# A change to a kernel

A Trainium2 kernel in raw Bass. Each change is traced through the code before it is run; then its result is given, and at the end why.

## The inputs

From the reference program:

~~~python
D_MODEL = 1024
BATCH = 1
SEQ = 2048
DEPTH = 1
MIX_WIDTH = D_MODEL
SSM_WIDTH = MIX_WIDTH // 2
CONV_WIDTH = MIX_WIDTH - SSM_WIDTH
SSM_GROUP = 16
SSM_N_GROUPS = SSM_WIDTH // SSM_GROUP
SSM_STATE = 64
CONV_HEAD_DIM = 64
CONV_N_HEADS = CONV_WIDTH // CONV_HEAD_DIM
CONV_K = 3
DT_MIN = 0.001
DT_MAX = 0.1
EPS = 1e-6
IN_COLS = 2 * SSM_WIDTH + 4 * CONV_WIDTH
GRID_W = 64
CTX_LEN = 256
D_MIX = D_MODEL
F_WIDTH = D_MIX // 4
N_FGROUPS = 4
FGROUP_DIM = F_WIDTH // N_FGROUPS
SSD_WIDTH = D_MIX - F_WIDTH
SSD_HEAD_DIM = 64
SSD_HEADS = SSD_WIDTH // SSD_HEAD_DIM
SSD_GROUPS = 4
HEADS_PER_GROUP = SSD_HEADS // SSD_GROUPS
D_STATE = 128
BC_WIDTH = SSD_GROUPS * D_STATE
CONV_DIM = SSD_WIDTH + 2 * BC_WIDTH
D_CONV = 7
CHUNK = 128
XBC_OFF = F_WIDTH + SSD_WIDTH
IN_WIDTH = XBC_OFF + CONV_DIM + 2 * SSD_HEADS
D_FF = -(-8 * D_MODEL // (3 * 256)) * 256
N_MOD = 6
_drawn_inputs = setup_inputs
def setup_inputs(seed=0):
    out = dict(first_inputs(seed))
    for name, value in second_inputs(seed + 1).items():
        if name != "x":
            out[name + "_2"] = value
    return out
def setup_inputs(seed=0):
    import zlib
    import numpy as np
    out = dict(_drawn_inputs(seed))
    spreads = {}
    factors = {'norm_gain': 2.893,
     'ssm_a_re': 64.0,
     'ssm_a_im': 41.312,
     'ssm_log_dt': 42.488,
     'ssm_b_re': 57.32,
     'ssm_b_im': 58.176,
     'ssm_c_re': 57.928,
     'ssm_c_im': 58.424,
     'ssm_d': 3.008,
     'b_glu': 187.088,
     'ctx_2': 43.432,
     'b_ada_2': 3.463,
     'conv_b_2': 8.0,
     'd_skip_2': 5.24,
     'c_ctx_2': 4.621}
    for name, (base, spread) in spreads.items():
        noise = np.random.default_rng([zlib.crc32(name.encode()), seed]).standard_normal(out[name].shape)
        drawn = base * np.exp(spread * noise) if base else spread * noise
        out[name] = __import__('jax').numpy.asarray(drawn.astype(out[name].dtype))
    for name, factor in factors.items():
        out[name] = (out[name] * factor).astype(out[name].dtype)
    return out
~~~

## The kernel

This version passes the check below. Parts that the changes do not touch are left out, as marked.

~~~python
from contextlib import ExitStack
import math
import numpy as np
# ... lines 4 to 9 stand in the diff
D = 1024
KD = D // P
L = 2048
LC = 256
LT = L + LC
TILES = L // P
NB = 512
LB = L // NB
EPS = 1e-6
# ... lines 19 to 23 left out
QP = G1 // 2
HALF = NC8 // P
SB = 16
NSB = NC8 // SB
# ... lines 28 to 30 left out
HEADS, HD, SG, ST = 12, 64, 4, 128
HR = HEADS // SG
CONV_DIM = SW + 2 * SG * ST
XT_ = CONV_DIM // P
KC = 7
ROWLEN = 64
XBC = FW + SW
NCH = L // P
CCH = LC // P
FF = 2816
FT = FF // P
class Mem:
    def __init__(self, nc, stage):
# ... lines 44 to 49 stand in the diff
        self.sems.append(self.nc.alloc_semaphore(f"{self.stage}_{name}"))
        return self.sems[-1]
    def block(self):
        return self.stack.enter_context(self.nc.Block())
    def __enter__(self):
        self.stack.__enter__()
        return self
    def __exit__(self, *e):
        self.stack.__exit__(*e)
# ... lines 59 to 61 left out
def over(ap, shape):
    return ap.broadcast_to(list(shape))
def columns(vec, tiles):
    return vec.rearrange("(k p) -> p k", p=P)
def every_partition(vec, n=P):
    return vec.partition_broadcast(n)
def make_constants(nc, ident, ones):
    with Mem(nc, "const") as m:
        zeroed, made = m.sem("zeroed"), m.sem("made")
        block = m.block()
        @block.gpsimd
        def _(pool):
            nc.gpsimd.memset(ident[:, :], 0.0).then_inc(zeroed, 1)
            nc.gpsimd.memset(ones[:, :], 1.0).then_inc(made, 1)
            pool.wait_ge(zeroed, 1)
            nc.gpsimd.affine_select(out=ident[:, :], in_=ident[:, :], compare_op=ALU.not_equal, fill=1.0,
                                    base=0, pattern=[[-1, P]], channel_multiplier=1).then_inc(made, 1)
            pool.wait_ge(made, 2)
def norm_to_columns(nc, stage, src, tiles, dst, col0, ident, gain, modulation=None):
    with Mem(nc, stage) as m:
        x = m.sb("x", P, 2, D)
        xn = m.sb("xn", P, 2, D)
        junk = m.sb("junk", P, D)
        stat = m.sb("stat", P, 2, 4)
# ... lines 86 to 88 left out
        eps = m.sb("eps", P, 1)
        ps = [m.ps(f"ps{i}", P, KD, P) for i in range(2)]
        vec = m.sem("vec")
        loaded = [m.sem(f"loaded{i}") for i in range(2)]
        squared, rooted, inverted, scaled = m.sem("squared"), m.sem("rooted"), m.sem("inverted"), m.sem("scaled")
        turned, placed, mul_done = m.sem("turned"), m.sem("placed"), m.sem("mul_done")
        ab, eps_set = m.sem("ab"), m.sem("eps_set")
        block = m.block()
# ... lines 97 to 121 left out
        def _(dve):
# ... lines 123 to 130 left out
            with dve.Fori(0, tiles // 2) as i:
                for j in range(2):
# ... lines 133 to 138 left out
                    to = dst[:, :, bass.ds(col0 + (2 * i + j) * P, P)]
# ... lines 140 to 146 left out
        def _(pe):
            with pe.Fori(0, tiles // 2) as i:
                for j in range(2):
                    pe.wait_ge(scaled, 2 * i + j + 3)
                    pe.wait_ge(placed, 2 * i + j + 1)
                    for k in range(KD):
                        t = nc.tensor.transpose(ps[j][:, k, :], xn[:, j, k * P:(k + 1) * P], ident[:, :])
                    t.then_inc(turned, 1)
def short_convolution(nc, xn, w_in, conv_w, out_t):
    with Mem(nc, "sc") as m:
# ... lines 157 to 164 left out
        loaded = [m.sem(f"loaded{i}") for i in range(2)]
        stored, free = m.sem("stored"), m.sem("free")
        proj, h_out, z_out, drained, step, whole = (m.sem(n) for n in ("proj", "h_out", "z_out", "drained", "step", "whole"))
        block = m.block()
        H, B, C, Z = range(4)
# ... lines 170 to 240 left out
        def _(pool):
            pool.sem_inc(free, 2)
            with pool.Fori(0, CW // P // 2) as i:
                for b in range(2):
                    pool.wait_ge(whole, 2 * i + b + 1)
                    pool.dma_start(out_t[bass.ds(SSM_W // P + 2 * i + b, 1), :, :].rearrange("k p l -> p (k l)"),
                                   y[:, b, :]).then_inc(stored, 16)
                    pool.wait_ge(stored, 16 * (2 * i + b) + 16)
                    pool.sem_inc(free, 1)
def silu_projection(nc, stage, xn, w, tiles, out_t):
    with Mem(nc, stage) as m:
        wt = m.sb("wt", P, 2, KD, P)
        sg = m.sb("sg", P, 2, NB)
        y = m.sb("y", P, 2, L)
        ps = [m.ps(f"ps{i}", P, NB) for i in range(2)]
        loaded = [m.sem(f"loaded{i}") for i in range(2)]
        stored, free = m.sem("stored"), m.sem("free")
        proj, gated, done = m.sem("proj"), m.sem("gated"), m.sem("done")
        block = m.block()
        wv = w.rearrange("(k p) c -> p k c", p=P)
        @block.sync
        def _(sp):
            with sp.Fori(0, tiles // 2) as i:
                for b in range(2):
                    sp.wait_ge(proj, (2 * i + b + 1) * LB)
                    sp.dma_start(wt[:, b, :, :], wv[:, :, bass.ds((2 * i + b) * P, P)]).then_inc(loaded[b], 16)
# ... lines 267 to 279 left out
        def _(act):
            nc.scalar.preload_act_table(ACT.Sigmoid)
            with act.Fori(0, tiles // 2) as i:
                for b in range(2):
                    for n in range(LB):
                        t = (2 * i + b) * LB + n
                        act.wait_ge(proj, t + 2 * LB + 1)
                        act.wait_ge(done, t + 1)
                        nc.scalar.activation(sg[:, n % 2, :], ps[n % 2][:, :], ACT.Sigmoid).then_inc(gated, 1)
        @block.vector
        def _(dve):
            dve.sem_inc(done, 2)
            with dve.Fori(0, tiles // 2) as i:
                for b in range(2):
                    dve.wait_ge(free, 2 * i + b + 1)
                    for n in range(LB):
                        dve.wait_ge(gated, (2 * i + b) * LB + n + 1)
                        nc.vector.tensor_tensor(y[:, b, n * NB:(n + 1) * NB], ps[n % 2][:, :], sg[:, n % 2, :], ALU.mult)\
                          .then_inc(done, 1)
        @block.gpsimd
        def _(pool):
            pool.sem_inc(free, 2)
            with pool.Fori(0, tiles // 2) as i:
                for b in range(2):
                    pool.wait_ge(done, (2 * i + b + 1) * LB + 2)
                    pool.dma_start(out_t[bass.ds(2 * i + b, 1), :, :].rearrange("k p l -> p (k l)"),
                                   y[:, b, :]).then_inc(stored, 16)
                    pool.wait_ge(stored, 16 * (2 * i + b) + 16)
                    pool.sem_inc(free, 1)
# ... lines 309 to 338 left out
        block = m.block()
# ... lines 340 to 366 left out
        def _(act):
            act.wait_ge(par, 96)
            nc.scalar.activation(sc[:, DT, :], dt[:, :], ACT.Exp).then_inc(act_done, 1)
            act.wait_ge(for_act, 1)
            nc.scalar.activation(sc[:, MAG, :], sc[:, X, :], ACT.Exp).then_inc(act_done, 1)
            act.wait_ge(for_act, 2)
            nc.scalar.activation(sc[:, SIN, :], sc[:, R, :], ACT.Sin).then_inc(act_done, 1)
            nc.scalar.activation(sc[:, COS, :], sc[:, N, :], ACT.Sin).then_inc(act_done, 1)
        @block.gpsimd
        def _(pool):
            nc.gpsimd.memset(kp[:, :, :], 0.0).then_inc(k_pad, 1)
# ... lines 378 to 525 left out
        loaded, cut, proj, kept, turned, placed = (m.sem(n) for n in ("loaded", "cut", "proj", "kept", "turned", "placed"))
        block = m.block()
        N = T8 // 2
        @block.sync
        def _(sp):
            sp.dma_start(w[:, :, :], w_u.rearrange("(k p) c -> p k c", p=P)).then_inc(loaded, 16)
# ... lines 532 to 584 left out
        made, kept, link, zero = (m.sem(n) for n in ("made", "kept", "link", "zero"))
        block = m.block()
        @block.tensor
        def _(pe):
            for r in range(QP):
                if r >= 4:
                    pe.wait_ge(kept, r - 3)
                for ri in range(2):
                    for g in range(2):
                        mm = nc.tensor.matmul(ps[r % 4][S1 * g:S1 * g + S1, ri, :], vw[:, ri, r, S1 * g:S1 * g + S1],
                                              uc[:, 2 * r + g, :], start=True, stop=True)
                mm.then_inc(made, 1)
        @block.scalar
        def _(act):
            for r in range(QP):
                act.wait_ge(made, r + 1)
                nc.scalar.activation(st[:, :, r, 1:NC8], ps[r % 4][:, :, 0:NC8 - 1], ACT.Copy).then_inc(kept, 1)
# ... lines 602 to 648 left out
        made, kept, turned, placed = (m.sem(n) for n in ("made", "kept", "turned", "placed"))
        block = m.block()
# ... lines 651 to 689 left out
        def _(dve):
            for half in range(HALF):
                to = yt[:, :, half * P * T8:(half + 1) * P * T8].rearrange("p t (c j) -> p t j c", j=T8)
                for j in range(T8):
                    dve.wait_ge(turned, half * T8 + j + 1)
                    nc.vector.tensor_copy(to[:, :, j, :], pst[j % 2][:, :, :]).then_inc(placed, 1)
def s5_gate(nc, yt, w_glu, b_glu, silu_z, out_t):
    KS = SSM_W // P
    with Mem(nc, "glu") as m:
        w = m.sb("w", P, KS, SSM_W)
        bias = m.sb("bias", P, KS)
        z = m.sb("z", P, 2, L)
        o = m.sb("o", P, 2, L)
        sg = m.sb("sg", P, 2, NB)
        ps = [m.ps(f"ps{i}", P, NB) for i in range(2)]
        loaded, biased = m.sem("loaded"), m.sem("biased")
        z_in = [m.sem(f"z_in{i}") for i in range(2)]
        stored = [m.sem(f"stored{i}") for i in range(2)]
        proj, gated, half_done, done = (m.sem(n) for n in ("proj", "gated", "half_done", "done"))
        block = m.block()
# ... lines 710 to 762 left out
        xr = m.sb("xr", P, 2, D)
        h = m.sb("h", P, 2, D)
        o = m.sb("o", P, 2, D)
        junk = m.sb("junk", P, D)
        stat = m.sb("stat", P, 2, 4)
        eps = m.sb("eps", P, 1)
        ps = [m.ps(f"ps{i}", P, D) for i in range(2)]
        w_in, eps_set = m.sem("w_in"), m.sem("eps_set")
        y_in = [m.sem(f"y_in{i}") for i in range(2)]
        x_in = [m.sem(f"x_in{i}") for i in range(2)]
        proj, added, squared, rooted, inverted, normed, stored, free = (
            m.sem(n) for n in ("proj", "added", "squared", "rooted", "inverted", "normed", "stored", "free"))
        block = m.block()
        rows_in = x.rearrange("(t p) d -> t p d", p=P)
        rows_out = x2.rearrange("(t p) d -> t p d", p=P)
# ... lines 778 to 839 left out
def modulations(nc, c, c_ctx, w_ada, b_ada, mod):
    NM = 6 * D
# ... lines 842 to 844 left out
        sg = m.sb("sg", P, KD, 2)
        row = m.sb("row", 2, NM)
        bias = m.sb("bias", 2, NM)
        ps = [m.ps(f"ps{i}", 2, NB) for i in range(2)]
        c_in, b_in, gated, ready = (m.sem(n) for n in ("c_in", "b_in", "gated", "ready"))
        loaded = [m.sem(f"loaded{i}") for i in range(2)]
        proj, added, stored = m.sem("proj"), m.sem("added"), m.sem("stored")
        block = m.block()
# ... lines 853 to 866 left out
        def _(act):
            act.wait_ge(c_in, 32)
            nc.scalar.activation(sg[:, :, :], cc[:, :, :], ACT.Sigmoid).then_inc(gated, 1)
# ... lines 870 to 895 left out
        bias = m.sb("bias", P, XT_)
        rows, half = L // ROWLEN, KC // 2
# ... lines 898 to 903 left out
        blocks = [(n * NB, NB) for n in range(LB)] + [(L, LC)]
        ps = [m.ps(f"ps{n}", P, NB) for n in range(len(blocks))]
        taps_in, padded = m.sem("taps_in"), m.sem("padded")
        loaded = [m.sem(f"loaded{i}") for i in range(2)]
        proj, kept, tap, silu, stored, free = (m.sem(n) for n in ("proj", "kept", "tap", "silu", "stored", "free"))
        block = m.block()
# ... lines 910 to 912 left out
        def _(sp):
            sp.dma_start(taps[:, :, :], conv_w.rearrange("(t p) k -> p t k", p=P)).then_inc(taps_in, 16)
            sp.dma_start(bias[:, :], columns(conv_b, XT_), allow_slow_non_contiguous=True).then_inc(taps_in, 16)
            with sp.Fori(0, XT_ // 2) as i:
                for b in range(2):
                    sp.wait_ge(proj, (2 * i + b + 1) * NBL)
                    sp.dma_start(wt[:, b, :, :], wv[:, :, bass.ds((2 * i + b) * P, P)]).then_inc(loaded[b], 16)
# ... lines 920 to 987 left out
def decays(nc, h_t, w_dt, dt_bias, a_log, decay_rows, totals, decay_cols, ident):
    R2 = 64
    CH = LT // P
    with Mem(nc, "dec") as m:
        w = m.sb("w", P, KD, R2)
        bias, al = m.sb("bias", R2, 1), m.sb("al", R2, 1)
# ... lines 994 to 996 left out
        cols = m.sb("cols", P, CH, 3, R2)
        blocks = [(n * NB, NB) for n in range(LB)] + [(L, LC)]
        ps = [m.ps(f"ps{n}", R2, NB) for n in range(len(blocks))]
        pst = [m.ps(f"pst{n}", P, 3, R2) for n in range(2)]
        zeroed, loaded, proj, kept, link, exped, ready, turned, placed, stored = (
            m.sem(n) for n in ("zeroed", "loaded", "proj", "kept", "link", "exped", "ready", "turned", "placed", "stored"))
        block = m.block()
# ... lines 1004 to 1027 left out
        def _(pool):
            nc.gpsimd.memset(w[:, :, :], 0.0).then_inc(zeroed, 1)
            nc.gpsimd.memset(bias[:, :], 0.0).then_inc(zeroed, 1)
            nc.gpsimd.memset(al[:, :], 0.0).then_inc(zeroed, 1)
# ... lines 1032 to 1046 left out
        def _(act):
            act.wait_ge(loaded, 96)
            nc.scalar.activation(al[:, :], al[:, :], ACT.Exp).then_inc(exped, 1)
            act.wait_ge(kept, 1)
            nc.scalar.activation(e[:, :], n_[:, :], ACT.Exp).then_inc(exped, 1)
            act.wait_ge(kept, 2)
            nc.scalar.activation(wgt[:, :], wgt[:, :], ACT.Exp).then_inc(exped, 1)
            nc.scalar.activation(etot[:, :], tot[:, :], ACT.Exp).then_inc(exped, 2)
# ... lines 1055 to 1106 left out
        mm = nc.tensor.matmul(pss[:, g // 2, (g % 2) * HR * HD:(g % 2 + 1) * HR * HD], rows[:, XR + g, :],
                              xw[:, g * HR:(g + 1) * HR, :].rearrange("p h d -> p (h d)"), start=True, stop=True)
# ... lines 1109 to 1121 left out
        loaded, turned, kept, weighted, made, link = (m.sem(n) for n in ("loaded", "turned", "kept", "weighted", "made", "link"))
        block = m.block()
        work = [(0, 0, hf, True), (0, 1, hb, True), (1, 0, hf, False), (1, 1, hb, False)]
        @block.sync
        def _(sp):
            for c in range(CCH):
                sp.dma_start(xc[:, c, :, :], xbc[0:TS, :, L + c * P:L + (c + 1) * P].rearrange("k p l -> p k l")).then_inc(loaded, 16)
                sp.dma_start(dc[:, c, :, :].rearrange("p a b -> p (a b)"), decay_cols[NCH + c, :, :]).then_inc(loaded, 16)
            sp.dma_start(dec[:, :, :].rearrange("p c h -> p (c h)"), every_partition(totals.rearrange("c h -> (c h)")))\
              .then_inc(loaded, 16)
# ... lines 1132 to 1142 left out
        def _(act):
            for c in range(CCH):
                act.wait_ge(turned, c + 1)
                if c:
                    act.wait_ge(made, 2 * c)
                nc.scalar.activation(rows[:, :, :], pst[:, 0:TS, :], ACT.Copy).then_inc(kept, 1)
# ... lines 1149 to 1185 left out
        start, turned, kept, weighted, made, decayed, ahead, stored, free, begun = (
            m.sem(n) for n in ("start", "turned", "kept", "weighted", "made", "decayed", "ahead", "stored", "free", "begun"))
        loaded = [m.sem(f"loaded{i}") for i in range(2)]
        block = m.block()
# ... lines 1190 to 1219 left out
        def _(act):
            act.sem_inc(kept, 2)
            with act.Fori(0, NCH // 2) as i:
                for b in range(2):
                    t = 2 * i + b
                    act.wait_ge(turned, t + 3)
                    act.wait_ge(made, t + 1)
                    nc.scalar.activation(rows[:, b, :, :], pst[b][:, 0:TS, :], ACT.Copy).then_inc(kept, 1)
# ... lines 1228 to 1270 left out
def ssd_outputs(nc, xbc, silu_z, decay_rows, totals, decay_cols, d_skip, hf, hb_in, y_t, ident, ones):
# ... lines 1272 to 1274 left out
    with Mem(nc, "so") as m:
# ... lines 1276 to 1286 left out
        cs = m.sb("cs", P, H2, P)
# ... lines 1288 to 1296 left out
        start, masks, begun = m.sem("start"), m.sem("masks"), m.sem("begun")
        loaded = [m.sem(f"loaded{i}") for i in range(2)]
        stored = [m.sem(f"stored{i}") for i in range(2)]
# ... lines 1300 to 1303 left out
        block = m.block()
        A, DT, W = 64, 0, 128
# ... lines 1306 to 1379 left out
        def _(dve):
# ... lines 1381 to 1390 left out
            with dve.Fori(0, NCH // 2) as i:
                for b in range(2):
# ... lines 1393 to 1425 left out
                    for k in range(XR):
                        last = nc.vector.scalar_tensor_tensor(out=y[:, b, k, :], in0=xc[:, b, k, :], scalar=skip[:, k:k + 1],
# ... lines 1428 to 1432 left out
        def _(pool):
# ... lines 1434 to 1440 left out
            with pool.Fori(0, NCH // 2) as i:
                for b in range(2):
# ... lines 1443 to 1446 left out
                    for x, hh, n in heads[HEADS:]:
                        last = nc.gpsimd.tensor_scalar(seg[:, n, :], decay[:, b, n, :], dc[:, b, A + 32 * x + hh:A + 32 * x + hh + 1],
# ... lines 1449 to 1469 left out
def fourier_mix(nc, h_t, w_u, over_b, over_c, over_a, y_t):
# ... lines 1471 to 1474 left out
    with Mem(nc, "fo") as m:
# ... lines 1476 to 1486 left out
        psg = [m.ps(f"psg{i}", P, FT2, 2 * P) for i in range(2)]
        psh = [m.ps(f"psh{i}", P, FT2, 2 * P) for i in range(2)]
        psy = [m.ps(f"psy{i}", P, FT2, P) for i in range(2)]
        (loaded, cut, proj, kept_u, made_g, kept_g, cut_g, made_h, kept_h, made_y, kept_y, stored) = (m.sem(n) for n in (
            "loaded", "cut", "proj", "kept_u", "made_g", "kept_g", "cut_g", "made_h", "kept_h", "made_y", "kept_y", "stored"))
        block = m.block()
# ... lines 1493 to 1520 left out
        def _(dve):
# ... lines 1522 to 1533 left out
            with dve.Fori(0, B // 2) as i:
                for b in range(2):
# ... lines 1536 to 1539 left out
                    to = y[:, :, :].rearrange("p t (k1 k2) -> p t k1 k2", k2=B)[:, :, :, bass.ds(t, 1)].rearrange("p t a b -> p t (a b)")
# ... lines 1541 to 1576 left out
def output_rows_2(nc, y_t, w_out, g_ssd, g_post, gate, x2, x3, ones):
    KF = FW // P
    KS = SW // P
    with Mem(nc, "or2") as m:
        w = m.sb("w", P, KD, D)
        gs = m.sb("gs", P, KS)
        gg = m.sb("gg", P, 2, D)
        y = m.sb("y", P, 2, KD, P)
        sq = m.sb("sq", P, 2, KS, P)
        xr = m.sb("xr", P, 2, D)
        h = m.sb("h", P, 2, D)
        o = m.sb("o", P, 2, D)
        junk = m.sb("junk", P, D)
        stat = m.sb("stat", P, 2, 8)
        eps = m.sb("eps", P, 1)
# ... lines 1592 to 1594 left out
        w_in, eps_set, scaled_w = m.sem("w_in"), m.sem("eps_set"), m.sem("scaled_w")
        y_in = [m.sem(f"y_in{i}") for i in range(2)]
        x_in = [m.sem(f"x_in{i}") for i in range(2)]
        (squared_y, summed, root_y, f_out, proj_f, proj, inv, mixed, squared, rooted, normed, added, stored, free) = (
            m.sem(n) for n in ("squared_y", "summed", "root_y", "f_out", "proj_f", "proj", "inv", "mixed", "squared", "rooted",
                               "normed", "added", "stored", "free"))
        block = m.block()
        rows_in = x2.rearrange("(t p) d -> t p d", p=P)
        rows_out = x3.rearrange("(t p) d -> t p d", p=P)
# ... lines 1604 to 1642 left out
        def _(act):
# ... lines 1644 to 1646 left out
            with act.Fori(0, TILES // 2) as i:
                for b in range(2):
# ... lines 1649 to 1659 left out
                    nc.scalar.activation(stat[:, b, 3:4], stat[:, b, 2:3], ACT.Sqrt, scale=1.0 / D, bias=eps[:, :]).then_inc(rooted, 1)
        @block.vector
        def _(dve):
            nc.vector.memset(eps[:, :], EPS).then_inc(eps_set, 1)
# ... lines 1664 to 1666 left out
            nc.vector.tensor_tensor(gg[:, 0, :], gg[:, 0, :], gg[:, 1, :], ALU.mult).then_inc(scaled_w, 1)
            dve.wait_ge(scaled_w, KS + 1)
            dve.sem_inc(mixed, 2)
            dve.sem_inc(added, 2)
            with dve.Fori(0, TILES // 2) as i:
                for b in range(2):
                    t = 2 * i + b
                    dve.wait_ge(root_y, t + 1)
                    nc.vector.reciprocal(stat[:, b, 1:2], stat[:, b, 0:1]).then_inc(inv, 1)
                    dve.wait_ge(inv, 2 * t + 1)
                    dve.wait_ge(proj, t + 3)
                    dve.wait_ge(f_out, t + 2)
                    nc.vector.scalar_tensor_tensor(out=h[:, b, :], in0=pss[b][:, :], scalar=stat[:, b, 1:2], in1=h[:, b, :],
                                                   op0=ALU.mult, op1=ALU.add).then_inc(mixed, 1)
                    dve.wait_ge(rooted, t + 1)
                    nc.vector.reciprocal(stat[:, b, 4:5], stat[:, b, 3:4]).then_inc(inv, 1)
                    dve.wait_ge(inv, 2 * t + 2)
                    dve.wait_ge(free, t + 1)
                    nc.vector.scalar_tensor_tensor(out=o[:, b, :], in0=h[:, b, :], scalar=stat[:, b, 4:5], in1=gg[:, 0, :],
                                                   op0=ALU.mult, op1=ALU.mult).then_inc(normed, 1)
                    dve.wait_ge(normed, t + 1)
                    dve.wait_ge(x_in[b], 16 * i + 16)
                    nc.vector.tensor_tensor(o[:, b, :], o[:, b, :], xr[:, b, :], ALU.add).then_inc(added, 1)
        @block.gpsimd
        def _(pool):
            pool.sem_inc(free, 2)
            with pool.Fori(0, TILES // 2) as i:
                for b in range(2):
                    t = 2 * i + b
                    pool.wait_ge(added, t + 3)
# ... lines 1697 to 1827 stand in the diff
        make_constants(nc, ident, ones)
        modulations(nc, d["c_2"][0], d["c_ctx_2"], d["w_ada_2"][0], d["b_ada_2"][0], d["s_mod"])
        w_in = d["w_in"][0]
        with Mem(nc, "m1") as m1:
            uc = m1.sb("uc", P, G1, NC8)
            with Mem(nc, "m1a") as m2:
                xn = m2.sb("xn", P, KD, L)
                norm_to_columns(nc, "n1", d["x"][0], TILES, xn, 0, ident, d["norm_gain"][0])
                silu_projection(nc, "z1", xn, w_in[:, SSM_W:2 * SSM_W], SSM_W // P, d["s_z1"])
# ... lines 1837 to 1850 left out
        mod, modc = (lambda i: d["s_mod"][0, i * D:(i + 1) * D]), (lambda i: d["s_mod"][1, i * D:(i + 1) * D])
        with Mem(nc, "m3") as m3:
# ... lines 1853 to 1856 left out
            convolved_projection(nc, ht, w_in2[:, XBC:XBC + CONV_DIM], d["conv_w_2"][0], d["conv_b_2"][0], d["s_xbc"])
            decays(nc, ht, w_in2[:, XBC + CONV_DIM:], d["dt_bias_2"][0], d["a_log_2"][0], d["s_decay_rows"],
                   d["s_totals"], d["s_decay_cols"], ident)
            fourier_mix(nc, ht, w_in2[:, 0:FW], d["t_over_b"], d["t_over_c"], d["t_over_a"], d["s_y2"])
        with Mem(nc, "m4") as m4:
            hf, hb = m4.sb("hf", P, HEADS, HD), m4.sb("hb", P, HEADS, HD)
            context_states(nc, d["s_xbc"], d["s_totals"], d["s_decay_cols"], hf[:, :, :], hb[:, :, :], ident)
            backward_states(nc, d["s_xbc"], d["s_totals"], d["s_decay_cols"], hb, d["s_hb"], ident)
# ... lines 1865 to 1875 stand in the diff
    "s_z2": (SW // P, P, L), "s_xbc": (XT_, P, LT), "s_decay_rows": (LT // P, 2 * HEADS, P), "s_totals": (LT // P, 2 * HEADS),
    "s_decay_cols": (LT // P, P, 3 * 64), "s_hb": (NCH, P, HEADS * HD), "s_y2": (KD, P, L), "s_x3": (L, D),
}
_INS = ["x", "norm_gain", "w_in", "ssm_a_re", "ssm_a_im", "ssm_log_dt", "ssm_b_re", "ssm_b_im", "ssm_c_re", "ssm_c_im",
        "ssm_d", "w_glu", "b_glu", "conv_w", "w_out", "final_norm_gain", "c_2", "ctx_2", "c_ctx_2", "w_ada_2", "b_ada_2",
        "g_pre_mix_2", "g_post_mix_2", "g_pre_ffn_2", "g_post_ffn_2", "w_in_2", "conv_w_2", "conv_b_2", "dt_bias_2",
        "a_log_2", "d_skip_2", "g_ssd_2", "w_out_2", "w_gate_2", "w_up_2", "w_down_2"]
def kernel(**inputs):
# ... lines 1884 to 1892 left out
    for name, shape in SCRATCH.items():
# ... lines 1894 to 1898 left out
~~~

## The check

Each version is built for the chip and then run in the instruction-level simulator with its race detector on. The run must end, and the outputs must be finite and agree with the reference within bounds. A version can fail by a data race, a semaphore race, a deadlock, NaN or inf, wrong values, a read of memory that it has not written, or a refusal by the build. The simulator fills memory that was never written with NaN and refuses most reads of bytes that still belong to an earlier tile.

## Change 1, to the kernel above

~~~diff
--- before.py
+++ after.py
@@ -4,6 +4,7 @@
 import concourse.bass as bass
 from concourse import mybir
 F32 = mybir.dt.float32
+F32R = mybir.dt.float32r
 ALU = mybir.AluOpType
 ACT = mybir.ActivationFunctionType
 P = 128
@@ -44,6 +45,8 @@
         self.nc, self.stage, self.stack, self.sems = nc, stage, ExitStack(), []
     def sb(self, name, *shape):
         return self.stack.enter_context(self.nc.sbuf_tensor(f"{self.stage}_{name}", list(shape), F32))
+    def sb_r(self, name, *shape):
+        return self.stack.enter_context(self.nc.sbuf_tensor(f"{self.stage}_{name}", list(shape), F32R))
     def ps(self, name, *shape):
         return self.stack.enter_context(self.nc.psum_tensor(f"{self.stage}_{name}", list(shape), F32))
     def sem(self, name):
@@ -1697,131 +1700,331 @@
                     pool.dma_start(rows_out[bass.ds(t, 1), :, :].rearrange("t p d -> p (t d)"), o[:, b, :]).then_inc(stored, 16)
                     pool.wait_ge(stored, 16 * t + 16)
                     pool.sem_inc(free, 1)
-def feed_forward(nc, h_t, w_gate, w_up, w_down, g_post, gate, x3, out):
+def feed_forward(nc, x3, g_pre, shift, scale, w_gate, w_up, w_down, g_post, gate, out, ident):
     RT = NB // P
     DH = D // 2
+    NF = 2 * FT
+    PIECES = 4
     with Mem(nc, "ff") as m:
-        wg = m.sb("wg", P, 2, 2, KD, P)
-        wd = m.sb("wd", P, 4, DH)
+        hraw = m.sb("hraw", P, KD, P)
+        hb_lo, hb_hi = m.sb_r("hb_lo", P, KD, NB), m.sb_r("hb_hi", P, KD, NB)
+        wg = m.sb("wg", P, 2, KD, P)
+        wg_lo, wg_hi = m.sb_r("wg_lo", P, 2, 2, KD, P), m.sb_r("wg_hi", P, 2, 2, KD, P)
+        wd = m.sb("wd", P, PIECES, DH)
+        wd_lo, wd_hi = m.sb_r("wd_lo", P, PIECES, DH), m.sb_r("wd_hi", P, PIECES, DH)
+        a_lo = m.sb_r("a_lo", P, PIECES, NB)
+        a_hi = m.sb_r("a_hi", P, PIECES, NB)
         act_t = m.sb("act", P, FT, NB)
         sg = m.sb("sg", P, 2, NB)
-        gg = m.sb("gg", P, 2, D)
-        xr = m.sb("xr", P, RT, D)
+        gg = m.sb("gg", P, D)
+        xt = m.sb("xt", P, 2, D)
+        xr = m.sb("xr", P, 2, D)
         h = m.sb("h", P, RT, D)
-        stat = m.sb("stat", P, RT, 4)
-        junk = m.sb("junk", P, D)
+        ncol = m.sb("ncol", P, 3, KD)
+        nstat = m.sb("nstat", P, 2, 4)
+        stat = m.sb("stat", P, RT, 5)
         eps = m.sb("eps", P, 1)
         psg = [m.ps(f"psg{i}", P, 2, NB) for i in range(2)]
         psd = [m.ps(f"psd{i}", P, NB) for i in range(RT)]
-        start, eps_set = m.sem("start"), m.sem("eps_set")
+        start, ready = m.sem("start"), m.sem("ready")
         loaded = [m.sem(f"loaded{i}") for i in range(2)]
-        d_in = [m.sem(f"d_in{i}") for i in range(4)]
-        (proj, gated, act_free, made, used, down, kept, squared, rooted, inv, normed, added, x_in, stored) = (m.sem(n) for n in (
-            "proj", "gated", "act_free", "made", "used", "down", "kept", "squared", "rooted", "inv", "normed", "added", "x_in", "stored"))
+        d_in = [m.sem(f"d_in{i}") for i in range(PIECES)]
+        xt_in = [m.sem(f"xt_in{i}") for i in range(2)]
+        (w_hi, w_lo, proj, gated, made, p_hi, p_lo, used, kept, squared, summed, rooted, inv, normed, added, stored) = (
+            m.sem(n) for n in ("w_hi", "w_lo", "proj", "gated", "made", "p_hi", "p_lo", "used", "kept", "squared", "summed",
+                               "rooted", "inv", "normed", "added", "stored"))
+        x_in = [m.sem(f"x_in{i}") for i in range(2)]
+        (n_sq, n_root, n_inv, n_scaled, n_turned, n_placed, n_shift, n_hi, n_lo) = (
+            m.sem(n) for n in ("n_sq", "n_root", "n_inv", "n_scaled", "n_turned", "n_placed", "n_shift", "n_hi", "n_lo"))
+        h_free, begun = m.sem("h_free"), m.sem("begun")
         block = m.block()
         gv, uv = (w.rearrange("(k p) c -> p k c", p=P) for w in (w_gate, w_up))
         dv = w_down.rearrange("(f p) d -> f p d", p=P)
         rows_in = x3.rearrange("(t p) d -> p t d", p=P)
         rows_out = out.rearrange("(t p) d -> p t d", p=P)
-        NF = 2 * FT
+        LOAD_AT = (0, 0, 10, 16)
+        SCALE_AT = (4, 8, 14, 20)
+        TURN_AT = (8, 13, 19, 25)
+        PLACE_AT = (9, 14, 20, 26)
+        WEIGHTS_AT = (10, 33)
+        SPLIT_AT = (26, 38)
+        DEPTH_ = 3
+        def blocks(eng, body):
+            with eng.Fori(0, LB - 1) as n:
+                body(n, False)
+            body(LB - 1, True)
+        def piece(j):
+            return j // FT, j % FT, j % PIECES
         @block.sync
         def _(sp):
-            sp.dma_start(gg[:, 0, :], every_partition(g_post)).then_inc(start, 16)
-            sp.dma_start(gg[:, 1, :], every_partition(gate)).then_inc(start, 16)
-            with sp.Fori(0, LB) as n:
-                with sp.Fori(0, FT // 2) as i:
+            sp.dma_start(gg[:, :], every_partition(g_post)).then_inc(start, 16)
+            sp.dma_start(sg[:, :, :].rearrange("p a b -> p (a b)"), every_partition(gate)).then_inc(start, 16)
+            for i, v in enumerate((g_pre, shift, scale)):
+                sp.dma_start(ncol[:, i, :], columns(v, KD), allow_slow_non_contiguous=True).then_inc(start, 16)
+            def load_rows(n, r):
+                sp.wait_ge(n_turned, n * RT + r + 1)
+                sp.dma_start(xt[:, r % 2, :], rows_in[:, bass.ds(n * RT + r, 1), :].rearrange("p t d -> p (t d)"))\
+                  .then_inc(xt_in[r % 2], 16)
+            def load_tile(n, t, b):
+                for x, v in enumerate((gv, uv)):
+                    sp.wait_ge(w_lo, n * (2 * FT) + 2 * t + x + 1)
+                    sp.dma_start(wg[:, x, :, :], v[:, :, bass.ds(t * P, P)]).then_inc(loaded[x], 16)
+            def load_piece(n, j):
+                half, f, s = piece(j)
+                sp.wait_ge(p_lo, n * (2 * NF) + 2 * j + 1)
+                sp.dma_start(wd[:, s, :], dv[f, :, half * DH:(half + 1) * DH]).then_inc(d_in[s], 16)
+            def body(n, last):
+                with sp.Fori(0, FT // 2 - 1) as i:
                     for b in range(2):
-                        t = n * FT + 2 * i + b
-                        sp.wait_ge(proj, t + 1)
-                        for x, v in enumerate((gv, uv)):
-                            sp.dma_start(wg[:, b, x, :, :], v[:, :, bass.ds((2 * i + b) * P, P)]).then_inc(loaded[b], 16)
-                for half in range(2):
-                    for f in range(FT):
-                        s = (half * FT + f) % 4
-                        sp.wait_ge(used, n * NF + half * FT + f + 1)
-                        sp.dma_start(wd[:, s, :], dv[f, :, half * DH:(half + 1) * DH]).then_inc(d_in[s], 16)
+                        load_tile(n, 2 * i + b + 2, b)
+                for j in range(NF):
+                    load_piece(n, j)
+                    if not last:
+                        for r in range(RT):
+                            if LOAD_AT[r] == j:
+                                load_rows(n + 1, r)
+                        for b in range(2):
+                            if WEIGHTS_AT[b] == j:
+                                load_tile(n + 1, b, b)
+            load_rows(0, 0)
+            load_rows(0, 1)
+            load_tile(0, 0, 0)
+            load_rows(0, 2)
+            load_rows(0, 3)
+            load_tile(0, 1, 1)
+            blocks(sp, body)
         @block.tensor
         def _(pe):
             pe.sem_inc(proj, 2)
             pe.sem_inc(used, 4)
-            with pe.Fori(0, LB) as n:
+            pe.sem_inc(n_turned, 2)
+            def turn(n, r):
+                pe.wait_ge(n_scaled, n * RT + r + 1)
+                pe.wait_ge(n_placed, n * RT + r + 1)
+                for k in range(KD):
+                    x, c = k // 4, (k % 4) * P
+                    t = nc.tensor.transpose(psg[r % 2][:, x, c:c + P], xt[:, r % 2, k * P:(k + 1) * P], ident[:, :])
+                t.then_inc(n_turned, 1)
+            def three(to, left, right, first, last):
+                for p, (x, y) in enumerate(((0, 0), (0, 1), (1, 0))):
+                    mm = nc.tensor.matmul(to, left[x], right[y], start=(first and p == 0), stop=(last and p == 2))
+                return mm
+            def body(n, last):
+                pe.wait_ge(n_lo, (n + 1) * RT + 1)
+                pe.wait_ge(n_placed, (n + 1) * RT + 2)
+                pe.sem_inc(begun, 1)
                 with pe.Fori(0, FT // 2) as i:
                     for b in range(2):
                         t = n * FT + 2 * i + b
-                        pe.wait_ge(loaded[b], (n * (FT // 2) + i) * 32 + 32)
+                        pe.wait_ge(w_lo, n * (2 * FT) + 4 * i + 2 * b + 4)
                         pe.wait_ge(made, t + 1)
                         for x in range(2):
                             for k in range(KD):
-                                mm = nc.tensor.matmul(psg[b][:, x, :], wg[:, b, x, k, :], h_t[:, k, bass.ds(n * NB, NB)],
-                                                      start=(k == 0), stop=(k == KD - 1))
+                                mm = three(psg[b][:, x, :], (wg_hi[:, b, x, k, :], wg_lo[:, b, x, k, :]),
+                                           (hb_hi[:, k, :], hb_lo[:, k, :]), k == 0, k == KD - 1)
                         mm.then_inc(proj, 1)
                 pe.wait_ge(made, n * FT + FT + 2)
-                for half in range(2):
-                    pe.wait_ge(kept, 2 * n + half + 1)
-                    for f in range(FT):
-                        s = (half * FT + f) % 4
-                        pe.wait_ge(d_in[s], n * (NF // 4 * 16) + 16 * ((half * FT + f) // 4) + 16)
+                for j in range(NF):
+                    half, f, s = piece(j)
+                    if f == 0:
+                        pe.wait_ge(kept, 2 * n + half + 1)
+                    pe.wait_ge(p_lo, n * (2 * NF) + 2 * j + 2 + 2 * PIECES)
+                    for r in range(RT):
+                        rs = slice(r * P, (r + 1) * P)
+                        mm = three(psd[r][:, :], (a_hi[:, s, rs], a_lo[:, s, rs]),
+                                   (wd_hi[:, s, :], wd_lo[:, s, :]), f == 0, f == FT - 1)
+                    mm.then_inc(used, 1)
+                    if not last:
                         for r in range(RT):
-                            mm = nc.tensor.matmul(psd[r][:, :], act_t[:, f, r * P:(r + 1) * P], wd[:, s, :],
-                                                  start=(f == 0), stop=(f == FT - 1))
-                        mm.then_inc(used, 1)
+                            if TURN_AT[r] == j:
+                                turn(n + 1, r)
+            for r in range(RT):
+                turn(0, r)
+            blocks(pe, body)
         @block.scalar
         def _(act):
-            act.wait_ge(eps_set, 1)
+            act.wait_ge(ready, 3)
             act.sem_inc(kept, 1)
-            with act.Fori(0, LB) as n:
+            def root(n, r):
+                act.wait_ge(xt_in[r % 2], n * (RT // 2 * 16) + 16 * (r // 2) + 16)
+                nc.scalar.activation(sg[:, :, :].rearrange("p a b -> p (a b)"), xt[:, r % 2, :], ACT.Square, accum_out=nstat[:, r % 2, 0:1]).then_inc(n_sq, 1)
+                act.wait_ge(n_sq, n * RT + r + 1)
+                nc.scalar.activation(nstat[:, r % 2, 1:2], nstat[:, r % 2, 0:1], ACT.Sqrt, scale=1.0 / D, bias=eps[:, :])\
+                  .then_inc(n_root, 1)
+            def tile_hi(n, i, b):
+                t = n * FT + 2 * i + b
+                act.wait_ge(proj, t + 1)
+                for x in range(2):
+                    act.wait_ge(loaded[x], 16 * t + 16)
+                    nc.scalar.activation(wg_hi[:, b, x, :, :], wg[:, x, :, :], ACT.Copy).then_inc(w_hi, 1)
+            def piece_hi(n, j):
+                half, f, s = piece(j)
+                act.wait_ge(used, n * NF + j + 1)
+                act.wait_ge(d_in[s], n * (NF // PIECES * 16) + 16 * (j // PIECES) + 16)
+                nc.scalar.activation(wd_hi[:, s, :], wd[:, s, :], ACT.Copy).then_inc(p_hi, 1)
+                nc.scalar.activation(a_hi[:, s, :], act_t[:, f, :], ACT.Copy).then_inc(p_hi, 1)
+            def body(n, last):
                 nc.scalar.preload_act_table(ACT.Silu)
-                with act.Fori(0, FT // 2) as i:
+                def silu(i, b):
+                    t = n * FT + 2 * i + b
+                    act.wait_ge(proj, t + 3)
+                    act.wait_ge(made, t + 1)
+                    nc.scalar.activation(sg[:, b, :], psg[b][:, 0, :], ACT.Silu).then_inc(gated, 1)
+                with act.Fori(0, FT // 2 - 1) as i:
                     for b in range(2):
-                        t = n * FT + 2 * i + b
-                        act.wait_ge(proj, t + 3)
-                        act.wait_ge(made, t + 1)
-                        nc.scalar.activation(sg[:, b, :], psg[b][:, 0, :], ACT.Silu).then_inc(gated, 1)
-                for half in range(2):
-                    act.wait_ge(used, n * NF + (half + 1) * FT + 4)
-                    if half == 0:
-                        act.wait_ge(added, n + 1)
-                    for r in range(RT):
-                        last = nc.scalar.activation(h[:, r, half * DH:(half + 1) * DH], psd[r][:, :], ACT.Copy)
-                    last.then_inc(kept, 1)
-                act.wait_ge(kept, 2 * n + 3)
-                for r in range(RT):
-                    nc.scalar.activation(junk[:, :], h[:, r, :], ACT.Square, accum_out=stat[:, r, 0:1]).then_inc(squared, 1)
-                    act.wait_ge(squared, n * RT + r + 1)
-                nc.scalar.activation(stat[:, :, 1:2], stat[:, :, 0:1], ACT.Sqrt, scale=1.0 / D, bias=eps[:, :]).then_inc(rooted, 1)
-                act.wait_ge(stored, 16 * n + 16)
-                act.dma_start(xr[:, :, :], rows_in[:, bass.ds(n * RT, RT), :]).then_inc(x_in, 16)
-                act.wait_ge(added, n + 2)
-                act.dma_start(rows_out[:, bass.ds(n * RT, RT), :], xr[:, :, :]).then_inc(stored, 16)
-            act.wait_ge(stored, 16 * LB + 16)
+                        silu(i, b)
+                        tile_hi(n, i + 1, b)
+                for b in range(2):
+                    silu(FT // 2 - 1, b)
+                act.wait_ge(made, n * FT + FT + 2)
+                for j in range(DEPTH_):
+                    piece_hi(n, j)
+                for j in range(NF):
+                    if j + DEPTH_ < NF:
+                        piece_hi(n, j + DEPTH_)
+                    if not last:
+                        for r in range(RT):
+                            if SCALE_AT[r] == j:
+                                root(n + 1, r)
+                        for b in range(2):
+                            if SPLIT_AT[b] == j:
+                                tile_hi(n + 1, 0, b)
+                    if j % FT == FT - 1:
+                        half = j // FT
+                        act.wait_ge(used, n * NF + (half + 1) * FT + 4)
+                        if half == 0:
+                            act.wait_ge(h_free, n + 1)
+                        cols = slice(half * DH, (half + 1) * DH)
+                        for r in range(RT):
+                            to = nc.scalar.activation(h[:, r, cols], psd[r][:, :], ACT.Copy)
+                        to.then_inc(kept, 1)
+                        act.wait_ge(kept, 2 * n + half + 2)
+                        for r in range(RT):
+                            nc.scalar.activation(sg[:, 0, :], h[:, r, cols], ACT.Square, accum_out=stat[:, r, half:half + 1])\
+                              .then_inc(squared, 1)
+                            act.wait_ge(squared, n * (2 * RT) + half * RT + r + 1)
+                act.wait_ge(summed, n + 1)
+                nc.scalar.activation(stat[:, :, 3:4], stat[:, :, 2:3], ACT.Sqrt, scale=1.0 / D, bias=eps[:, :]).then_inc(rooted, 1)
+            for r in range(RT):
+                root(0, r)
+            tile_hi(0, 0, 0)
+            tile_hi(0, 0, 1)
+            blocks(act, body)
         @block.vector
         def _(dve):
-            nc.vector.memset(eps[:, :], EPS).then_inc(eps_set, 1)
-            dve.wait_ge(start, 32)
-            nc.vector.tensor_tensor(gg[:, 0, :], gg[:, 0, :], gg[:, 1, :], ALU.mult).then_inc(eps_set, 1)
-            dve.wait_ge(eps_set, 2)
+            nc.vector.memset(eps[:, :], EPS).then_inc(ready, 1)
+            dve.wait_ge(start, 80)
+            nc.vector.tensor_tensor(gg[:, :], gg[:, :], sg[:, :, :].rearrange("p a b -> p (a b)"), ALU.mult).then_inc(ready, 1)
+            nc.vector.scalar_tensor_tensor(out=ncol[:, 0, :], in0=ncol[:, 2, :], scalar=1.0, in1=ncol[:, 0, :],
+                                           op0=ALU.add, op1=ALU.mult).then_inc(ready, 1)
+            dve.wait_ge(ready, 3)
             dve.sem_inc(made, 2)
-            dve.sem_inc(added, 1)
-            dve.sem_inc(stored, 16)
-            with dve.Fori(0, LB) as n:
-                dve.wait_ge(used, n * NF + 4)
-                dve.sem_inc(act_free, 1)
-                with dve.Fori(0, FT // 2) as i:
+            dve.sem_inc(n_placed, 2)
+            dve.sem_inc(h_free, 1)
+            dve.sem_inc(n_lo, 1)
+            dve.sem_inc(w_lo, 2)
+            dve.sem_inc(p_lo, 2 * PIECES)
+            def scaled_rows(n, r):
+                dve.wait_ge(n_root, n * RT + r + 1)
+                nc.vector.reciprocal(nstat[:, r % 2, 2:3], nstat[:, r % 2, 1:2]).then_inc(n_inv, 1)
+                dve.wait_ge(n_inv, n * RT + r + 1)
+                nc.vector.tensor_scalar(xt[:, r % 2, :], xt[:, r % 2, :], nstat[:, r % 2, 2:3], None, ALU.mult).then_inc(n_scaled, 1)
+            def place(n, r):
+                dve.wait_ge(n_turned, n * RT + r + 3)
+                dve.wait_ge(n_lo, n * RT + r + 1)
+                nc.vector.tensor_tensor(hraw[:, :, :],
+                                        psg[r % 2][:, :, :].rearrange("p x (k l) -> p (x k) l", l=P),
+                                        over(ncol[:, 0, :, None], (P, KD, P)), ALU.mult).then_inc(n_placed, 1)
+            def tile_lo(n, t, b):
+                for x in range(2):
+                    dve.wait_ge(w_hi, n * (2 * FT) + 2 * t + x + 1)
+                    nc.vector.tensor_tensor(wg_lo[:, b, x, :, :], wg[:, x, :, :], wg_hi[:, b, x, :, :].bitcast(F32),
+                                            ALU.subtract).then_inc(w_lo, 1)
+            def piece_lo(n, j):
+                half, f, s = piece(j)
+                dve.wait_ge(p_hi, n * (2 * NF) + 2 * j + 2)
+                nc.vector.tensor_tensor(wd_lo[:, s, :], wd[:, s, :], wd_hi[:, s, :].bitcast(F32), ALU.subtract)\
+                  .then_inc(p_lo, 1)
+                nc.vector.tensor_tensor(a_lo[:, s, :], act_t[:, f, :], a_hi[:, s, :].bitcast(F32), ALU.subtract).then_inc(p_lo, 1)
+            def body(n, last):
+                def multiply(t, b):
+                    dve.wait_ge(gated, n * FT + t + 1)
+                    nc.vector.tensor_tensor(act_t[:, bass.ds(t, 1), :].rearrange("p f l -> p (f l)"),
+                                            psg[b][:, 1, :], sg[:, b, :], ALU.mult).then_inc(made, 1)
+                with dve.Fori(0, FT // 2 - 1) as i:
                     for b in range(2):
-                        t = n * FT + 2 * i + b
-                        dve.wait_ge(gated, t + 1)
-                        nc.vector.tensor_tensor(act_t[:, bass.ds(2 * i + b, 1), :].rearrange("p f l -> p (f l)"),
-                                                psg[b][:, 1, :], sg[:, b, :], ALU.mult).then_inc(made, 1)
+                        multiply(2 * i + b, b)
+                        tile_lo(n, 2 * i + b + 2, b)
+                for b in range(2):
+                    multiply(FT - 2 + b, b)
+                dve.wait_ge(made, n * FT + FT + 2)
+                for j in range(DEPTH_):
+                    piece_lo(n, j)
+                for j in range(NF):
+                    if j + DEPTH_ < NF:
+                        piece_lo(n, j + DEPTH_)
+                    if not last:
+                        for r in range(RT):
+                            if SCALE_AT[r] == j:
+                                scaled_rows(n + 1, r)
+                            if PLACE_AT[r] == j:
+                                place(n + 1, r)
+                        for b in range(2):
+                            if SPLIT_AT[b] == j:
+                                tile_lo(n + 1, b, b)
+                dve.wait_ge(squared, (n + 1) * (2 * RT))
+                nc.vector.tensor_tensor(stat[:, :, 2:3], stat[:, :, 0:1], stat[:, :, 1:2], ALU.add).then_inc(summed, 1)
                 dve.wait_ge(rooted, n + 1)
-                nc.vector.reciprocal(stat[:, :, 2:3], stat[:, :, 1:2]).then_inc(inv, 1)
+                nc.vector.reciprocal(stat[:, :, 4:5], stat[:, :, 3:4]).then_inc(inv, 1)
                 dve.wait_ge(inv, n + 1)
                 for r in range(RT):
-                    last = nc.vector.scalar_tensor_tensor(out=h[:, r, :], in0=h[:, r, :], scalar=stat[:, r, 2:3], in1=gg[:, 0, :],
-                                                          op0=ALU.mult, op1=ALU.mult)
-                last.then_inc(normed, 1)
-                dve.wait_ge(normed, n + 1)
-                dve.wait_ge(x_in, 16 * n + 16)
-                nc.vector.tensor_tensor(xr[:, :, :], h[:, :, :], xr[:, :, :], ALU.add).then_inc(added, 1)
+                    nc.vector.scalar_tensor_tensor(out=h[:, r, :], in0=h[:, r, :], scalar=stat[:, r, 4:5], in1=gg[:, :],
+                                                   op0=ALU.mult, op1=ALU.mult).then_inc(normed, 1)
+            for r in range(RT):
+                scaled_rows(0, r)
+                place(0, r)
+            tile_lo(0, 0, 0)
+            tile_lo(0, 1, 1)
+            blocks(dve, body)
+        @block.gpsimd
+        def _(pool):
+            pool.wait_ge(start, 80)
+            def shift_and_split(n, r):
+                cs = slice(r * P, (r + 1) * P)
+                pool.wait_ge(n_placed, n * RT + r + 3)
+                nc.gpsimd.tensor_tensor(hraw[:, :, :], hraw[:, :, :], over(ncol[:, 1, :, None], (P, KD, P)), ALU.add)\
+                  .then_inc(n_shift, 1)
+                pool.wait_ge(n_shift, n * RT + r + 1)
+                pool.sem_inc(begun, 1)
+                nc.gpsimd.tensor_copy(hb_hi[:, :, cs], hraw[:, :, :]).then_inc(n_hi, 1)
+                pool.wait_ge(n_hi, n * RT + r + 1)
+                nc.gpsimd.tensor_tensor(hb_lo[:, :, cs], hraw[:, :, :], hb_hi[:, :, cs].bitcast(F32), ALU.subtract)\
+                    .then_inc(n_lo, 1)
+            def load_residual(n, r):
+                pool.dma_start(xr[:, r % 2, :], rows_in[:, bass.ds(n * RT + r, 1), :].rearrange("p t d -> p (t d)"))\
+                    .then_inc(x_in[r % 2], 16)
+            def body(n, last):
+                load_residual(n, 0)
+                load_residual(n, 1)
+                if not last:
+                    for r in range(RT):
+                        shift_and_split(n + 1, r)
+                for r in range(RT):
+                    t = n * RT + r
+                    pool.wait_ge(x_in[r % 2], n * (RT // 2 * 16) + 16 * (r // 2) + 16)
+                    pool.wait_ge(normed, t + 1)
+                    pool.sem_inc(begun, 1)
+                    nc.gpsimd.tensor_tensor(h[:, r, :], h[:, r, :], xr[:, r % 2, :], ALU.add).then_inc(added, 1)
+                    pool.wait_ge(added, t + 1)
+                    pool.sem_inc(begun, 1)
+                    pool.dma_start(rows_out[:, bass.ds(t, 1), :].rearrange("p t d -> p (t d)"), h[:, r, :]).then_inc(stored, 16)
+                    if r + 2 < RT:
+                        load_residual(n, r + 2)
+                pool.wait_ge(stored, n * (16 * RT) + 16 * RT)
+                pool.sem_inc(h_free, 1)
+            for r in range(RT):
+                shift_and_split(0, r)
+            blocks(pool, body)
 def program(nc, d):
     with Mem(nc, "all") as m:
         ident, ones = m.sb("ident", P, P), m.sb("ones", P, P)
@@ -1865,11 +2068,8 @@
             ssd_outputs(nc, d["s_xbc"], d["s_z2"], d["s_decay_rows"], d["s_totals"], d["s_decay_cols"], d["d_skip_2"][0],
                         hf, d["s_hb"], d["s_y2"], ident, ones)
         output_rows_2(nc, d["s_y2"], d["w_out_2"][0], d["g_ssd_2"][0], d["g_post_mix_2"][0], mod(2), d["s_x2"], d["s_x3"], ones)
-        with Mem(nc, "m5") as m5:
-            h2 = m5.sb("h2", P, KD, L)
-            norm_to_columns(nc, "n3", d["s_x3"], TILES, h2, 0, ident, d["g_pre_ffn_2"][0], (mod(3), mod(4)))
-            feed_forward(nc, h2, d["w_gate_2"][0], d["w_up_2"][0], d["w_down_2"][0], d["g_post_ffn_2"][0], mod(5), d["s_x3"],
-                         d["out"][0])
+        feed_forward(nc, d["s_x3"], d["g_pre_ffn_2"][0], mod(3), mod(4), d["w_gate_2"][0], d["w_up_2"][0], d["w_down_2"][0],
+                     d["g_post_ffn_2"][0], mod(5), d["out"][0], ident)
 SCRATCH = {
     "s_mod": (2, 6 * D),
     "s_z1": (SSM_W // P, P, L), "s_y1": (KD, P, L), "s_kernels": (H1, G1, 7 * H1 + P), "s_x2": (L, D),
~~~

### Trace

1. Hunks in order.
 - Header: `F32R` is added.
 - `Mem.sb_r`: SBUF tensors of that dtype.
 - `feed_forward`: rewritten. It takes rows of `x3` and does the pre-norm itself (`xt`, `nstat`, `ncol`, `hraw`, `hb_*`). Weights and activations are split into hi and lo parts (`wg_*`, `wd_*`, `a_*`). `psg` is shared between transposes and gate/up products. About 39 semaphores are used, and the GpSimd queue gains work.
 - `program`: `m5`, `h2` and the `n3` norm go; the call carries `mod(3)`, `mod(4)`, `ident`.

2. Space per partition, in bytes:
 - `hraw` 4096, `hb_*` 32768, `wg` 8192, `wg_*` 32768, `wd` 8192, `wd_*` 16384, `a_*` 16384: 118784.
 - `act` 45056, `sg` 4096, `gg` 4096, `xt` 8192, `xr` 8192, `h` 16384: 204800.
 - Small ones 96+32+80+4 = 212, `ident` and `ones` 1024: 206036.
 - The Trainium skill's SBUF page leaves about 208 KiB, so about 6,800 bytes stay free. PSUM: `psg` 2×2 banks plus `psd` 4 banks = 8, exactly full.

3. Start-up constants. Five DMAs raise `start` by 16 each; every wait is for 80, the full sum. DVE folds `gate` from `sg` into `gg` and makes `(scale+1)*g` in `ncol[:,0]`, then waits `ready` 3. ACT also waits `ready` 3 before `root` overwrites `sg`, and `eps` is covered by the same wait. `ncol[:,1]` is read by GpSimd after its own wait on 80.

4. Could `xt` be reloaded too early? `n_turned` starts at 2, and `load_rows` waits `n*RT + r + 1`. For r=0,1 of block 0 that is met at once. For r=2 it is 3, so transpose 0 is complete. For block 1, r=0 it is 5, so transpose (0,2) is done, the previous user of slot 0. `turn` needs `n_scaled`, which needs `n_root`, which needs the Square. Thus ACT and DVE have left the slot too. `nstat` slots follow the same chain. `xt_in[r % 2]` waits 16, 16, 32, 32, then 48: one DMA in flight per semaphore.

5. Transposes and `psg`. `turn` waits `n_placed >= n*RT + r + 1` with seed 2, so place r-2 has emptied `psg[r % 2]`. Each of 8 transposes lands in `psg[r%2][:, k//4, ...]`, four per bank. Gate/up products of that block have left: PE passed `made >= n*FT + FT + 2` before any down piece. In the other direction PE waits `n_placed >= (n+1)*RT + 2`, all four places, before the next gate matmul. The view `"p x (k l) -> p (x k) l"` merges because x strides 512 = 4×128. One PSUM input only.

6. `hraw` and `hb_*`. `place` waits `n_lo >= n*RT + r + 1`; DVE seeds 1, so split r-1 is complete. Can two engines' increments of `n_lo` be confused? GpSimd's first needs `n_placed >= 3`, which DVE raises after its seed. GpSimd's three steps wait `n_shift`, `n_hi`, with the semaphore between them that the skill's GPSIMD page demands. `hb_*` of block n+1 is written after place (n+1,0), hence after PE's `turn` at j=8, when block n's gate products were read. PE waits `n_lo >= (n+1)*RT + 1` before using all four column slices. Closed.

7. Gate weights. `w_lo` seed 2.
 - `load_tile` global count G = 44n+2t+x waits G+1, so G-2, the same x of the previous tile, is subtracted; `wg[:, x]` is free. ACT's read is earlier through `w_hi`.
 - `tile_hi` waits `proj >= t+1`, seed 2: matmul t-2 is done, so `wg_hi[b]` and then `wg_lo[b]` are free.
 - PE waits `44n+4i+2b+4` = 2 + 2(t+1), both lo parts present.
 - Trips: tiles 0 and 1 at start-up, the loop of 10 trips makes 2 to 21, and the next block's 0 and 1 come at j=26 and 38. ACT and DVE agree; SP loads those two at j=10 and 33.

8. `sg` and `act_t`. `silu` waits `made >= t+1`, so the multiply of t-2 has read `sg[b]`. `root` at j=4 writes all of `sg`; ACT has passed `made` for all 22. `act_t` is read by `piece_hi` and `piece_lo`; DVE writes it again in the next block after its own last piece, whose `p_hi` covers ACT's read.

9. Down pieces, g = 44n+j.
 - `load_piece` waits `p_lo >= 2g+1`, seed 8: the wd subtraction of g-4 has finished.
 - `piece_hi` waits `used >= g+1`, seed 4: PE finished g-4, so `wd_hi`, `a_hi` are free; `d_in[s]` waits 16 per use, 176 per block, 44/4×16.
 - `piece_lo` waits `p_hi >= 2g+2`; PE waits `p_lo >= 2g+10`.
 At j=43, n=3: g=175, PE waits 360 = 8+2×176, the final value.

10. Can the interleaving deadlock?
 - SP at j=10 blocks in `load_rows(n+1,2)` until turn 0, which PE does after matmul 8. Pieces through 10 are loaded and turn 0 needs scaling at j=4. It frees.
 - SP at j=16 waits turn 1, PE j=13, scaled at 8. It frees without ACT's `piece_hi(17)` at j=14, which needs piece 17.
 - DVE j=9 `place` waits turn 0 of PE j=8, while PE j=8 needs only `piece_lo(8)`, issued at DVE j=5. Places at 14, 20, 26 pair with turns 13, 19, 25 the same way; scales 14 and 20 have rows from SP 10 and 16.
 - SP at j=33 waits `tile_lo(n+1,0,0)` of DVE j=26; that tile was loaded at SP j=10, and ACT j=26 needs piece 29. It frees.
 - GpSimd block n needs place (n+1,3) at j=26; ACT at j=21 needs only `h_free` of block n-1. No cycle.

11. Tail. `kept` seed 1: PE j=0 waits 2n+1, j=22 waits 2n+2, the first half copied. Squares wait `kept` 2n+half+2 and `squared` counts 8 per block. DVE sums after 8(n+1), ACT roots after `summed`, DVE inverts after `rooted`. Is `stat` rewritten early? ACT has waited `summed` of the last block, after DVE read the halves, and column 3 is rewritten after the next `summed`, past the reciprocal. `normed` is per row; GpSimd waits t+1 and `x_in`, adds, waits `added`, stores. Reloading `xr[r % 2]` follows `added`. `stored` is shared by four DMAs but waited only at the full 64(n+1), the safe total by the skill's DMA page. `h_free` then lets ACT overwrite `h` at j=21.

12. `begun` is raised by PE and GpSimd but never waited on, so no wait can confuse them.

13. Operands. Matmuls take both sides in `F32R`, written by ACT, DVE or GpSimd in that dtype, no DMA casting; DVE reads the hi part back by `.bitcast(F32)`. `three` forms hi·hi, hi·lo, lo·hi with start on the first and stop on the last, one bank per group. If hi rounds, lo holds the remainder, so the dropped term is small; if it does not, lo is zero. GpSimd touches only SBUF. All DVE inputs start at partition 0. The Trainium skill does not say more about the dtype's build rules. Shift and scale order rests on the names `mod(3)`, `mod(4)`; the former consumer lines are left out.

14. Weighing: no step ends in a fault. The riskiest new access is the transposes' reuse of `psg` inside the down phase; `pe.wait_ge(made, n * FT + FT + 2)` and the two `n_placed` waits close it. Residual doubt lies in the build's treatment of `F32R` and in precision. The forecast is a pass.

Verdict before the run: it passes the check (chance of passing: 83 in 100).

### Result

The version passed the check.

## Why change 1 passed

A near version deadlocked:

~~~text
DeadlockException: Deadlock detected!
simulate(): machine quiescent with 14 timeline(s) still parked — deadlock:
  Core 0: DVE waits for ACT, ACT waits for SP, SP waits for DVE.
  The program has branches, so an instruction said to be still to come may never run.
  Core 0: DVE is stuck at I-10154 (Reciprocal, kernel.py:1929): ff_n_root (Sem129) is 2 and must be >= 3. ACT I-9360 (Activation, kernel.py:1852) would add 1, but comes 1 instruction after I-9358, where ACT is stuck; 5 more instructions would add to it.
  Core 0: ACT is stuck at I-9358 (Activation, kernel.py:1850): ff_xt_in0 (Sem108) is 16 and must be >= 32. SP I-7321 (DMACopy, kernel.py:1766) would add 16, but comes 2 instru
~~~

From that version to this one:

~~~diff
--- before.py
+++ after.py
@@ -1790,7 +1790,7 @@
             load_rows(0, 1)
             load_tile(0, 0, 0)
-            load_tile(0, 1, 1)
             load_rows(0, 2)
             load_rows(0, 3)
+            load_tile(0, 1, 1)
             blocks(sp, body)
         @block.tensor
~~~

One place where a small reordering breaks the kernel is the sync queue's start-up order. On the vector queue, `tile_lo(0, 0, 0)` stands after all four trips of `scaled_rows(0, r)` and `place(0, r)`.

`w_lo` is seeded with 2, and `load_tile` waits for `2 * t + x + 1`. Tile 0 waits for 1 and 2, which the seed meets. Tile 1 waits for 3 first, so the first subtraction of `tile_lo(0, 0, 0)` must have completed.

The near version put `load_tile(0, 1, 1)` before `load_rows(0, 2)`. The message closes the ring: the Reciprocal waits for `ff_n_root` 3 and finds 2, the Activation waits for `ff_xt_in0` 32 and finds 16, and SP waits for DVE. SP's own wait is not printed; likely it is `w_lo` at 3.

Here `load_rows(0, 2)` and `load_rows(0, 3)` go out first. They wait for `n_turned` 3 and 4, with seed 2, so for turns 0 and 1 only. Rows 2 and 3 then reach ACT and DVE, `tile_lo(0, 0, 0)` runs, and `load_tile(0, 1, 1)` proceeds. The rule comes from the code: each queue issues in order, so a wait holds back what follows it.

On a chip. No chip run of this version is shown, and a pass in the simulator leaves that open.

The trace in hindsight. One clause is false: step 6 says that the GPSIMD page demands the semaphore between GpSimd's three steps. That page demands it where a different core wrote the partitions that are read, and here every operand starts at partition 0 and spans all 128, so each core reads what it wrote itself. Steps 4, 7 and 9 recount correctly. Step 10 is the trace's deadlock check, but it covers only the down phase. Step 7 places tiles 0 and 1 "at start-up" without testing their order against `load_rows(0, 2)`, where the near version deadlocked. Step 4 gives the right `n_turned` counts for those rows, so half of the argument is there.

The result settles, for this simulator and check, the doubts of step 13: the build accepts the `F32R` operands, the precision suffices, and the shift and scale order is right. That order rested on left-out lines. It also confirms that the space of step 2 fits.

To carry over. When a load queue mixes row loads and weight loads under seeded semaphores, trace its start-up order too: find each wait that the seed does not meet, and check that nothing behind it on that queue is needed to meet it.
